# A change to a kernel

A Trainium2 kernel in Tile. Each change is traced through the code before it is run; then its result is given, and at the end why.

## The inputs

From the reference program:

~~~python
D_MODEL = 1024
BATCH = 1
SEQ = 1024
DEPTH = 2
CHUNK = 64
Q_BLOCK = 128
FOX_HEADS = 8
FOX_HEAD_DIM = 64
FOX_WIDTH = FOX_HEADS * FOX_HEAD_DIM
POOL_WINDOWS = (2, 4, 8, 16)
POOL_GROUPS = len(POOL_WINDOWS)
POOL_WIDTH = D_MODEL - FOX_WIDTH
POOL_GROUP_DIM = POOL_WIDTH // POOL_GROUPS
EVEN_IN_WIDTH = 3 * FOX_WIDTH + FOX_HEADS + POOL_WIDTH
LRU_WIDTH = D_MODEL
LRU_HEADS = 4
LRU_HEAD_DIM = LRU_WIDTH // LRU_HEADS
CONV_WIDTH = 4
LRU_C = 8.0
D_FF = -(-8 * D_MODEL // (3 * 256)) * 256
RMS_EPS = 1e-6
DEPTH_2 = 1
MLSTM_HEADS = 4
MLSTM_WIDTH = D_MODEL
MLSTM_HEAD_DIM = MLSTM_WIDTH // MLSTM_HEADS
MLSTM_CHUNK = 128
S5_WIDTH = D_MODEL // 2
S5_GROUP = 16
S5_GROUPS = S5_WIDTH // S5_GROUP
S5_STATE = 64
DT_MIN = 0.001
DT_MAX = 0.1
N_BRANCHES = 2
NORM_EPS = 1e-6
IN_TOTAL = 3 * MLSTM_WIDTH + 2 * MLSTM_HEADS + 2 * S5_WIDTH + N_BRANCHES * D_MODEL
_first_inputs = second_inputs
_narrow_inputs = second_inputs
_drawn_inputs = setup_inputs
def setup_inputs(seed=0):
    out = dict(first_inputs(seed))
    for name, value in second_inputs(seed + 1).items():
        if name != "x":
            out[name + "_2"] = value
    return out
def setup_inputs(seed=0):
    import zlib
    import numpy as np
    out = dict(_drawn_inputs(seed))
    spreads = {}
    factors = {'od_b_a': 22.238, 'od_b_x': 8.0, 'b_i_2': 3.681, 'b_glu_2': 2.885}
    for name, (base, spread) in spreads.items():
        noise = np.random.default_rng([zlib.crc32(name.encode()), seed]).standard_normal(out[name].shape)
        drawn = base * np.exp(spread * noise) if base else spread * noise
        out[name] = __import__('jax').numpy.asarray(drawn.astype(out[name].dtype))
    for name, factor in factors.items():
        out[name] = (out[name] * factor).astype(out[name].dtype)
    return out
~~~

## The kernel

This version passes the check below. Parts that the changes do not touch are left out, as marked.

~~~python
from contextlib import ExitStack
import numpy as np
import concourse.bass as bass
import concourse.tile as tile
from concourse import mybir
from concourse._compat import with_exitstack
from concourse.masks import make_identity
F32 = mybir.dt.float32
F32R = mybir.dt.float32r
BF16 = mybir.dt.bfloat16
AF = mybir.ActivationFunctionType
ALU = mybir.AluOpType
AX = mybir.AxisListType
PSUM = bass.MemoryType.PSUM
D = 1024
NT = 8
T = 512
NH = 2
FFT = 22
EPS = 1e-6
NEG = -1e30
GATE, UP, DOWN = 0, 22, 0
I32 = mybir.dt.int32
PI = 3.141592653589793
MAGIC = 12582912.0
# ... lines 26 to 36 stand in the diff
        self.dp = P("dram", space=bass.MemoryType.DRAM)
        c = self.cp
        self.ident = c.tile([128, 128], F32, name="ident")
        make_identity(nc, self.ident)
        self.ones2 = c.tile([128, 2], F32, name="ones2")
        nc.vector.memset(self.ones2, 1.0)
        self.pv = c.tile([128, io["pv"].shape[1]], F32, name="pvt")
        nc.sync.dma_start(self.pv, io["pv"])
# ... lines 45 to 73 stand in the diff
    def t2(self, name, shape=(128, T), dt=F32, tag="t2", bufs=None):
        return self._t(shape, dt, tag, bufs or self.nt2, name)
    def small(self, name, shape, dt=F32, bufs=2):
        return self._t(shape, dt, name, bufs, name)
    def ps(self, name, shape=(128, T), dt=F32):
        return self.pp.tile(list(shape), dt, tag="ps", bufs=3, name=name)
    def pa(self, name, shape=(128, T), dt=F32):
        return self.pp.tile(list(shape), dt, tag="pa", bufs=3, name=name)
    def pn(self, name, shape=(128, T), dt=F32):
        return self.pp.tile(list(shape), dt, tag="pn", bufs=2, name=name)
# ... lines 84 to 95 stand in the diff
    def mm3(self, ps, sp, xs, ks=None, wk0=0):
        nc = self.nc
        n = len(xs)
        for k in range(n):
            h, l = sp[:, 0, wk0 + k], sp[:, 1, wk0 + k]
            nc.tensor.matmul(ps, h, xs[k][:, 0], start=k == 0, stop=False)
            nc.tensor.matmul(ps, h, xs[k][:, 1], start=False, stop=False)
            nc.tensor.matmul(ps, l, xs[k][:, 0], start=False, stop=k == n - 1)
    def split(self, src, name, scale=1.0, dst=None):
        nc = self.nc
        t = dst if dst is not None else self.t4(name)
        nc.scalar.activation(t[:, 0], src, AF.Copy, scale=scale)
        if scale == 1.0:
            nc.vector.tensor_tensor(t[:, 1], src, f(t[:, 0]), ALU.subtract)
        else:
            nc.vector.scalar_tensor_tensor(t[:, 1], src, scale, f(t[:, 0]), ALU.mult, ALU.subtract)
        return t
    def sumsq(self, xs):
        acc = None
        for x in xs:
            for i in range(2):
                acc = self.sumsq_step(acc, x[:, i])
        return acc
    def sumsq_step(self, acc, src):
        nc = self.nc
        q = self.t2("sq", tag="sq", bufs=2)
        nc.scalar.activation(q, src, AF.Square)
        if acc is not None:
            nc.vector.tensor_tensor(q, q, acc, ALU.add)
        return q
    def colsum(self, ss):
        pst = self.pn("sst")
# ... lines 128 to 138 stand in the diff
        nc.vector.reciprocal(r, s)
        t = self.small("nt", [128, 4])
        nc.vector.tensor_tensor(t, v, r, ALU.mult)
        nc.vector.tensor_tensor(t, t, r, ALU.mult)
        nc.vector.tensor_scalar(t, t, -0.5, 1.5, ALU.mult, ALU.add)
        nc.vector.tensor_tensor(r, r, t, ALU.mult)
        return r
    def bcast(self, r):
        pb = self.pn("rb")
        for b in range(4):
            self.nc.tensor.transpose(pb[:, 128 * b:128 * b + 128], r[:, b:b + 1].to_broadcast([128, 128]), self.ident)
        return pb
    def norm_steps(self, x, r, gname, gi, out):
        nc = self.nc
        pb = self.bcast(r)
        for k in range(NT):
            hf = self.t2("hf", tag="hf", bufs=2)
            nc.vector.scalar_tensor_tensor(hf, x[k // 2][:, k % 2], self.col(gname, gi * NT + k), pb, ALU.mult, ALU.mult)
            xs = self.t4("xs")
            nc.scalar.activation(xs[:, 0], hf, AF.Copy)
            nc.gpsimd.tensor_tensor(xs[:, 1], hf, f(xs[:, 0]), ALU.subtract)
            out.append(xs)
            yield
    def norm_apply(self, x, r, gname, gi):
        out = []
        self.drain(self.norm_steps(x, r, gname, gi, out))
        return out
    def finish_steps(self, h, m, ss, gname, gi, stats=True):
# ... lines 167 to 169 left out
        rs = self.rstd(ss, 1.0 / D)
        yield
        pb = self.bcast(rs)
        x, s2 = self.x[h], None
        for k in range(NT):
# ... lines 175 to 178 left out
            if stats:
                s2 = self.sumsq_step(s2, xa)
# ... lines 181 to 186 left out
    def finished(self):
        self.drain(self.fin)
    def x_spill(self, h):
        self.store_x(self.xres[h], self.x[h])
        self.x[h] = None
    def x_back(self, h):
        self.x[h] = self.load_x(self.xres[h])
    def proj_out(self, w, xs):
        nc = self.nc
        m, ss = [], None
        for c in range(4):
            mt = self.t4("m", dt=F32)
            for i, sp in enumerate(self.wpair(w, c)):
                ps = self.ps("po")
                self.mm3(ps, sp, xs)
                nc.scalar.activation(mt[:, i], ps, AF.Copy)
                ss = self.sumsq_step(ss, mt[:, i])
            m.append(mt)
        return m, ss
    def ffn(self, xs, l, hook=None, groups=(6, 6, 4, 6)):
        nc, io = self.nc, self.io
        m = [self.t4("macc", dt=F32) for _ in range(4)]
        ss = None
        g0 = 0
        for gi, gn in enumerate(groups):
            hid = []
            for j in range(g0, g0 + gn, 2):
                for i in range(2):
                    pg = self.ps("pg")
                    self.mm3(pg, self.wtile(io["wg"][l, j + i]), xs)
                    th = self.t2("th")
# ... lines 218 to 224 left out
            nb = self.start(hook()) if hook and gi == len(groups) - 1 else None
            for c in range(4):
                for i, sp in enumerate(self.wpair(io["wd"][l], c, slice(g0, g0 + gn))):
                    pd = self.ps("pd")
                    self.mm3(pd, sp, hid)
                    dst = m[c][:, i]
# ... lines 231 to 234 left out
                    if gi == len(groups) - 1:
                        ss = self.sumsq_step(ss, dst)
                    self.tick()
            if nb:
                self.drain(nb)
# ... lines 240 to 248 left out
    def store_x(self, dst, x):
        for k in range(4):
            self.nc.sync.dma_start(dst[256 * k:256 * k + 256].rearrange("(i p) t -> p i t", p=128), x[k])
# ... lines 252 to 255 left out
        nc.scalar.activation(e, e, AF.Exp, scale=-1.0)
# ... lines 257 to 272 left out
        sp = self.log1p_exp(lam, [128, NT])
# ... lines 274 to 286 left out
    def conv4(self, ps, wname, bname, k, halo, first, last, name):
        nc = self.nc
        w = lambda i: self.col(wname, i * NT + k)
        y = self.t2(name)
        nc.scalar.activation(y, ps, AF.Identity, scale=w(3), bias=self.col(bname, k))
        for i in range(3):
            s = 3 - i
            nc.vector.scalar_tensor_tensor(y[:, s:], ps[:, :T - s], w(i), y[:, s:], ALU.mult, ALU.add)
            if not first:
                nc.vector.scalar_tensor_tensor(y[:, :s], halo[:, i:], w(i), y[:, :s], ALU.mult, ALU.add)
        if not last:
            nc.vector.tensor_copy(halo, ps[:, T - 3:])
        return y
    def gelu2(self, ps, name, shape=(128, T)):
# ... lines 301 to 305 left out
        nc.scalar.activation(t, t, AF.Tanh, scale=0.7978845608028654)
# ... lines 307 to 310 left out
        for i, sp in enumerate(self.wpair(self.io["od_in"], 4 + hd)):
# ... lines 312 to 320 left out
        for sp in self.wpair(self.io["od_in"], hd):
# ... lines 322 to 348 left out
        nc.scalar.activation(e, e, AF.Sqrt, scale=0.25)
# ... lines 350 to 386 left out
    def xs_store(self, xs, h):
        for k in range(NT):
            self.nc.sync.dma_start(self.xsd[h][:, k], f(xs[k]))
    def xs_load(self, h):
        out = []
        for k in range(NT):
            t = self.t4("xs")
            self.nc.sync.dma_start(f(t), self.xsd[h][:, k])
            out.append(t)
        return out
    def wcols(self, src, name, nk=8, n=8):
        nc = self.nc
        raw = self.small(name + "r", [128, nk, n])
        nc.sync.dma_start(raw, src)
        sp = self.small(name, [128, 2, nk, n], F32R)
# ... lines 402 to 411 left out
        sp = self.wcols(w, "w8")
        pf = self.pn("pf")
# ... lines 414 to 416 left out
        pt = self.pn("pft")
# ... lines 418 to 425 left out
        lf = self.log_sigmoid(x, [128, 32])
        pc = self.pn("pc")
        for b in range(4):
            nc.tensor.transpose(pc[:8, 128 * b:128 * b + 128], lf[:, 8 * b:8 * b + 8], self.ident)
        cs = self.t2("cs")
# ... lines 431 to 438 left out
        nc, io = self.nc, self.io
        c0 = h * T
        ps = self.ps("pk")
# ... lines 442 to 454 left out
        ps = self.ps("pq")
# ... lines 456 to 466 left out
        ps = self.ps("pv")
        self.mm3(ps, self.wtile(io["ev_in"][8 + g]), xs)
        vf = self.t2("vf")
        nc.scalar.activation(vf, ps, AF.Copy)
        pt = self.pa("pvt")
# ... lines 472 to 474 left out
        pt = pt.rearrange("p (a d) -> p a d", d=64)
# ... lines 476 to 479 left out
    def attn(self, Q, KV, h, out):
        nc = self.nc
        for e in range(2):
# ... lines 483 to 497 left out
            pt = self.pn("pmt")
            nc.tensor.transpose(pt[:4, :128], mx[:, 0], self.ident)
            nm = self.small("nm", [4, 128], F32R)
# ... lines 501 to 503 left out
        of = self.t2("of")
        pd = self.pn("pden")
        for e in range(2):
            po = self.pn("pout")
            acc = None
            for j in range(n):
                kt, v = KV[j // 4]
                kt, jj = kt[e], j % 4
                t0 = max(0, j - 4 * h) * 128
# ... lines 513 to 521 left out
                P = self.t4("P")[:, :, :w]
# ... lines 523 to 526 left out
                lo = lambda **k: nc.tensor.matmul(po[:64, t0:], vj[:, 0], P[:, 1], **k)
# ... lines 528 to 533 left out
                if acc is None:
                    acc = p
# ... lines 536 to 538 left out
            ac = self.split(acc, "acc")
# ... lines 540 to 552 left out
    def pool(self, xs, h, out):
        nc, io = self.nc, self.io
        pw = self.wtile(io["ev_pw"])
        for c in range(2):
            for i, sp in enumerate(self.wpair(io["ev_in"], 6 + c)):
# ... lines 558 to 570 left out
                s, lo = u, 0
                k = 1
                while k < w:
                    s2 = self.t4("us", [128, T + 16], F32)
# ... lines 575 to 587 left out
                pf = self.t2("pf")
                nc.scalar.activation(pf, pp, AF.Copy, scale=self.col("ev_pool_scale", g))
                out.append(self.split(pf, "pout"))
    def even(self, xs, h):
# ... lines 592 to 594 left out
        for g in range(4):
            for _ in self.attn_proj(xs, g, h):
                self.tick(self.TA)
            self.drain()
            K, Q, v = self.kqv
            KV = []
            if h < NH - 1:
                for i, t in enumerate((K[0], K[1], v)):
                    nc.sync.dma_start(self.kvd[h][g][i], f(t).rearrange("p a b -> p (a b)") if i < 2 else f(t).rearrange("p a l d -> p (a l d)"))
            for hh in range(h):
                t = [self.t4("kl"), self.t4("kl"), self.t4("vl", [128, 8, 2, 64])]
                for i in range(3):
                    nc.sync.dma_start(f(t[i]).rearrange("p a b -> p (a b)") if i < 2 else f(t[i]).rearrange("p a l d -> p (a l d)"), self.kvd[hh][g][i])
                KV.append((t[:2], t[2]))
            KV.append((K, v))
# ... lines 610 to 612 left out
        self.drain()
        return out + pool
    TA = 8
    def setup_b2(self):
        nc, c = self.nc, self.cp
        self.hskip = c.tile([128, NT], F32, name="hskip")
        self.hhg = c.tile([128, NT], F32, name="hhg")
        self.hbglu = c.tile([128, 4], F32, name="hbglu")
        for t, n, w in ((self.hskip, "skip_a_2", 8), (self.hhg, "head_g_2", 8), (self.hbglu, "b_glu_2", 4)):
# ... lines 622 to 634 stand in the diff
        self.s5k = [d([128, 2, 128], F32, name=f"s5k{g}") for g in range(16)]
        self.s5r = [d([128, 2, 256], F32, name=f"s5r{g}") for g in range(16)]
        self.ubd = [d([128, 2, 4, 256], F32, name=f"ubd{k}") for k in range(4)]
        self.yd = [d([128, 4, 256], F32, name=f"yd{k}") for k in range(4)]
        self.oad = [d([128, NT, 2, T], F32, name=f"oad{h}") for h in range(NH)]
        self.xres = [d([D, T], F32, name=f"xres{h}") for h in range(NH)]
        self.rho4 = c.tile([128, 16], F32, name="rho4")
    def exp_acc(self, x):
        nc = self.nc
        S = [128, 16]
        k, r, p = (self.small("sx" + s, S) for s in "krp")
        nc.vector.tensor_scalar(k, x, 1.4426950408889634, -150.0, ALU.mult, ALU.max)
        nc.vector.tensor_scalar(k, k, 130.0, MAGIC, ALU.min, ALU.add)
        nc.vector.tensor_scalar(k, k, MAGIC, None, ALU.subtract)
# ... lines 649 to 656 left out
        ki = self.small("sxi", S, I32)
# ... lines 658 to 669 left out
    def s5_tables(self):
        nc, io = self.nc, self.io
        S = [128, 16]
        V, G = nc.vector, nc.gpsimd
# ... lines 674 to 691 left out
        t0, t1 = sm("t0"), sm("t1")
# ... lines 693 to 702 left out
        cs, sn = sm("cs"), sm("sn")
        nc.scalar.activation(sn, ang, AF.Sin)
        V.scalar_tensor_tensor(t1, ang, -1.0, ang, ALU.mult, ALU.max)
        nc.scalar.activation(cs, t1, AF.Sin, scale=-1.0, bias=self.halfpi)
# ... lines 707 to 732 left out
        qr, qi, den, nr = sm("qr"), sm("qi"), sm("den"), sm("nr")
# ... lines 734 to 749 left out
        for g0 in range(0, 16, GT):
# ... lines 751 to 768 left out
            for gi in range(GT):
# ... lines 770 to 779 left out
                pt = self.pn("s5pt", [128, 2, 128])
# ... lines 781 to 790 left out
                kf = self.t2("s5kf", [128, 128])
# ... lines 792 to 800 left out
        for g0 in range(0, 16, 2):
# ... lines 802 to 805 left out
            for k in range(8):
# ... lines 807 to 810 left out
                G.tensor_tensor(tm[0], R[:, :, 0, s], er, ALU.mult)
                G.tensor_tensor(tm[1], R[:, :, 1, s], ei, ALU.mult)
                G.tensor_tensor(R[:, :, 0, d], tm[0], tm[1], ALU.subtract)
                G.tensor_tensor(tm[0], R[:, :, 0, s], ei, ALU.mult)
                G.tensor_tensor(tm[1], R[:, :, 1, s], er, ALU.mult)
                G.tensor_tensor(R[:, :, 1, d], tm[0], tm[1], ALU.add)
                if k % 2:
                    yield
            for i in range(2):
                nc.sync.dma_start(self.s5r[g0 + i], R[:, i])
            yield
    def s5_in(self, xs, h):
        nc, io = self.nc, self.io
        for c in range(2):
            for i, sp in enumerate(self.wpair(io["w2_in"], 12 + c)):
                ps = self.ps("pub")
                self.mm3(ps, sp, xs)
                v = ps.rearrange("p (b j) -> p j b", j=4)
                u = self.t4("ub", [128, 2, 4, 128])
# ... lines 830 to 835 stand in the diff
        for gt in range(16):
            k, q = gt // 4, 32 * (gt % 4)
            UW = self.t4("s5UW", [128, 2, 512])
# ... lines 839 to 843 left out
            RM = self.t4("s5RM", [128, 2, 2, 256], F32)
            R, m3 = RM[:, 0], RM[:, 1]
            nc.sync.dma_start(R, self.s5r[gt])
            yield
            px = self.pn("s5px", [128, 2, 256])
# ... lines 849 to 852 left out
            co = R[:, 0:1].to_broadcast([128, 2, 256])
            si = R[:, 1:2].to_broadcast([128, 2, 256])
            mp = self.t4("s5mp", [128, 2, 2, 256], F32)
# ... lines 856 to 872 left out
            OK = self.t4("s5OK", [128, 2, 512])
# ... lines 874 to 877 left out
            yield
            py = self.pn("s5py", [128, 256])
            mm = nc.tensor.matmul
            mm(py, K[:, 0], U[:, 0], start=True, stop=False)
            mm(py, K[:, 0], U[:, 1], start=False, stop=False)
            mm(py, K[:, 1], U[:, 0], start=False, stop=False)
            for c in range(2):
                mm(py, O[:, c, 0], s[:, c, 0], start=False, stop=False)
                mm(py, O[:, c, 0], s[:, c, 1], start=False, stop=False)
                mm(py, O[:, c, 1], s[:, c, 0], start=False, stop=c == 1)
            y = self.gelu2(py, "s5y", [128, 256])
            for i in range(4):
                nc.sync.dma_start(self.yd[k][q:q + 32, i], y[32 * i:32 * i + 32])
            yield
    def mgates(self, xs, h):
# ... lines 893 to 1006 stand in the diff
            sb = slice(t0, t0 + 128)
            px = self.pa("mpx")[:, :w]
            for e in range(2):
                mm(px, ks[e][:, 0, sb], qs[e][:, 0, t0:], start=e == 0, stop=False)
# ... lines 1011 to 1105 stand in the diff
        yn, ys = [], []
        for k in range(4):
            t = self.t2("y5", [128, 4, 128])
            nc.sync.dma_start(t, self.yd[k][:, :, 128 * h:128 * h + 128])
            y = self.t2("y5n")
            G.tensor_scalar(y.rearrange("p (b i) -> p i b", i=4), t, 1.0, 0.0, ALU.mult, ALU.add)
            yn.append(y)
            ys.append(self.split(y, "y5s", 0.5))
        yb = []
        for c in range(2):
            wz = self.wpair(io["w2_in"], 14 + c)
            wg = self.wpair(io["w2_glu"], c)
            for i in range(2):
                k = 2 * c + i
                ps = self.ps("pzb")
                self.mm3(ps, wz[i], xs)
                z = self.t2("zb")
                nc.scalar.activation(z, ps, AF.Tanh, scale=0.5)
                V.scalar_tensor_tensor(z, z, 1.0, ps, ALU.add, ALU.mult)
                pg = self.ps("pgl")
                self.mm3(pg, wg[i], ys)
                t = self.t2("glu")
                nc.scalar.activation(t, pg, AF.Tanh, scale=0.5, bias=self.hbglu[:, k:k + 1])
# ... lines 1129 to 1134 stand in the diff
            pr = []
            for i in range(2):
                ps = self.ps("pg1")
                self.mm3(ps, w1[i], xs)
                t = self.t2("g1")
                nc.scalar.activation(t, ps, AF.Tanh, scale=0.5)
                pa = self.ps("pya")
# ... lines 1142 to 1147 stand in the diff
                self.mm3(ps, w2[i], xs)
                t = self.t2("g2")
                nc.scalar.activation(t, ps, AF.Tanh, scale=0.5)
                pb = self.ps("pyb")
                self.mm3(pb, wb[i], yb)
# ... lines 1153 to 1186 stand in the diff
        self.x, self.r = [None, None], [None, None]
        def load(h):
            self.x[h] = self.load_x(io["x"][:, h * T:h * T + T])
        def norm(h, gname, gi, out):
            return self.norm_steps(self.x[h], self.r[h], gname, gi, out)
        def first(h):
            load(h)
            t = self.x[h]
            return self.norm_apply(t, self.rstd(self.sumsq(t), 1.0 / D), "mix_pre_g", 0)
        xs[0] = first(0)
        for h in range(NH):
# ... lines 1198 to 1200 left out
            else:
                self.finished()
                xs[0] = self.norm_apply(self.x[0], self.r[0], "ffn_pre_g", 0)
            m, ss = self.proj_out(io["ev_out"], y)
            load(h)
            self.finish(h, m, ss, "mix_post_g", 0)
        def ffn(l, h, g, groups=(6, 6, 4, 6)):
# ... lines 1208 to 1211 left out
            m, ss = self.ffn(xs[h], l, hook, groups)
# ... lines 1213 to 1216 left out
        bg = self.start(self.s5_tables())
# ... lines 1218 to 1221 left out
        self.drain(bg)
        y, st = [[], []], {}
        for h in range(NH):
            for hd in range(4):
                if hd or not h:
                    self.odd_conv(xs[h], h, hd, st)
                    self.odd_gate(xs[h], hd, st)
                if h == 0 and hd == 1:
                    self.finished()
                    xs[1] = []
                    nb = self.start(norm(1, "mix_pre_g", 1, xs[1]))
                self.odd_rec(h, hd, st, y[h])
            if h == 0:
                self.drain(nb)
                self.x_spill(1)
                st = {}
                self.odd_conv(xs[1], 1, 0, st)
                self.odd_gate(xs[1], 0, st)
            else:
                self.finished()
                xs[0] = self.norm_apply(self.x[0], self.r[0], "ffn_pre_g", 1)
                self.x_spill(0)
            m, ss = self.proj_out(io["od_out"], y[h])
            self.x_back(h)
            self.finish(h, m, ss, "mix_post_g", 1)
        ffn(1, 0, ("ffn_pre_g", 1))
# ... lines 1248 to 1261 stand in the diff
    net.setup_l0()
    net.setup_l1()
    net.setup_b2()
    net.run(out)
def _blocks(w, c=128):
    k, n = w.shape
    return np.ascontiguousarray(w.reshape(k // 128, 128, n // c, c).transpose(2, 1, 0, 3))
def _pack(vecs):
    cols, m, o = [], {}, 0
    for name, v in vecs:
        a = np.asarray(v).reshape(-1, 128).T
        cols.append(a); m[name] = o; o += a.shape[1]
    return np.ascontiguousarray(np.concatenate(cols, 1)), m
def _layout(i):
# ... lines 1276 to 1278 left out
    V = [(n, a[n]) for n in ("mix_pre_g", "mix_post_g", "ffn_pre_g", "ffn_post_g", "ev_pool_scale", "od_conv_w", "od_conv_b", "od_b_a", "od_b_x", "od_lam",
         "norm_pre_g_2", "conv_w_2", "conv_b_2", "head_g_2", "skip_a_2", "b_glu_2", "norm_post_g_2")]
# ... lines 1281 to 1289 left out
    st = np.stack
# ... lines 1291 to 1302 left out
def kernel(**inputs):
# ... lines 1304 to 1308 left out
    arrays, io = {}, {"pvmap": pvmap}
    for name, a in lay.items():
        arrays[f"in_{name}_dram"] = a
        io[name] = nc.dram_tensor(f"in_{name}_dram", a.shape, mybir.dt.from_np(a.dtype), kind="ExternalInput").ap()
# ... lines 1313 to 1317 left out
~~~

## The check

Each version is built for the chip and then run in the instruction-level simulator with its race detector on. The run must end, and the outputs must be finite and agree with the reference within bounds. A version can fail by a data race, a semaphore race, a deadlock, NaN or inf, wrong values, a read of memory that it has not written, or a refusal by the build. The simulator fills memory that was never written with NaN and refuses most reads of bytes that still belong to an earlier tile. Tile gives a tile its slot at its first write; tiles of one tag take their slots in the order in which the code first writes them, while other ready work may be reordered; a deadlock over slots is found when the kernel is built.

## Change 1, to the kernel above

~~~diff
--- before.py
+++ after.py
@@ -26,11 +26,11 @@
 def f(ap):
     return ap.bitcast(F32)
 class Model:
-    def __init__(self, ctx, tc, io, slots=29, nraw=3, nwsp=4, nt2=14):
+    def __init__(self, ctx, tc, io, slots=30, nwsp=5, nt2=14):
         self.tc, self.nc, self.io = tc, tc.nc, io
         nc = self.nc
         P = lambda name, bufs=1, **k: ctx.enter_context(tc.tile_pool(name=name, bufs=bufs, **k))
-        self.nslots, self.nraw, self.nwsp, self.nt2 = slots, nraw, nwsp, nt2
+        self.nslots, self.nwsp, self.nt2 = slots, nwsp, nt2
         self.cp = P("const")
         self.p = P("work")
         self.pp = P("psum", space=PSUM)
@@ -45,29 +45,37 @@
         self.setup()
     bg = ()
     def tick(self, n=1):
-        for g in list(self.bg):
-            for _ in range(n):
-                if next(g, StopIteration) is StopIteration:
-                    self.bg.remove(g)
+        for e in list(self.bg):
+            e[2] += n * e[1]
+            while e[2] >= 1:
+                e[2] -= 1
+                if next(e[0], self) is self:
+                    self.bg.remove(e)
                     break
     def drain(self, g=None):
         if g is None:
             while self.bg:
                 self.tick()
-        else:
-            for _ in g:
-                pass
-            if g in self.bg:
-                self.bg.remove(g)
-    def start(self, g):
-        self.bg = list(self.bg) + [g]
+            return
+        for _ in g:
+            pass
+        self.bg = [e for e in self.bg if e[0] is not g]
+    def start(self, g, rate=1):
+        self.bg = list(self.bg) + [[g, rate, 0]]
         return g
     def setup(self):
         pass
     def col(self, name, k, n=1):
         o = self.io["pvmap"][name] + k
         return self.pv[:, o:o + n]
+    usage = None
     def _t(self, shape, dt, tag, bufs, name):
+        if self.usage is not None:
+            import math
+            self.usage.setdefault("_names", {})[name] = tag
+            b = math.prod(shape[1:]) * (2 if dt == BF16 else 4)
+            o = self.usage.get(tag, (0, 0))
+            self.usage[tag] = (max(o[0], b), bufs)
         return self.p.tile(list(shape), dt, tag=tag, bufs=bufs, name=name)
     def t4(self, name, shape=(128, 2, T), dt=F32R):
         return self._t(shape, dt, "t4", self.nslots, name)
@@ -84,12 +92,11 @@
     def wtile(self, src):
         nc = self.nc
         nk = src.shape[1]
-        raw = self.p.tile([128, 8, 128], F32, tag="raw", bufs=self.nraw, name="raw")
-        nc.sync.dma_start(raw[:, :nk], src)
         sp = self.p.tile([128, 2, 8, 128], F32R, tag="wsp", bufs=self.nwsp, name="wsp")
-        s = raw[:, :nk]
-        nc.gpsimd.tensor_scalar(sp[:, 0, :nk], s, 1.0, 0.0, ALU.mult, ALU.add)
-        nc.vector.tensor_tensor(sp[:, 1, :nk], s, f(sp[:, 0, :nk]), ALU.subtract)
+        lo = f(sp[:, 1, :nk])
+        nc.sync.dma_start(lo, src)
+        nc.gpsimd.tensor_scalar(sp[:, 0, :nk], lo, 1.0, 0.0, ALU.mult, ALU.add)
+        nc.vector.tensor_tensor(sp[:, 1, :nk], lo, f(sp[:, 0, :nk]), ALU.subtract)
         return sp
     def wpair(self, arr, c, ks=slice(None)):
         return [self.wtile(arr[2 * c + i][:, ks]) for i in range(2)]
@@ -128,11 +135,14 @@
         for b in range(4):
             self.nc.tensor.matmul(pst[:, 2 * b:2 * b + 2], ss[:, 128 * b:128 * b + 128], self.ones2, start=True, stop=True)
         return pst
-    def rstd(self, ss, inv_n, eps=EPS):
+    def rstd(self, ss, inv_n, eps=None):
         nc = self.nc
         pst = self.colsum(ss)
         v = self.small("nv", [128, 4])
-        nc.vector.tensor_scalar(v, pst[:, 0:8:2], inv_n, eps, ALU.mult, ALU.add)
+        if eps is None:
+            nc.vector.tensor_scalar(v, pst[:, 0:8:2], inv_n, EPS, ALU.mult, ALU.add)
+        else:
+            nc.vector.scalar_tensor_tensor(v, pst[:, 0:8:2], inv_n, eps, ALU.mult, ALU.add)
         s = self.small("nsq", [128, 4])
         nc.scalar.activation(s, v, AF.Sqrt)
         r = self.small("nr", [128, 4], bufs=4)
@@ -622,13 +632,11 @@
             nc.vector.tensor_scalar(t, self.col(n, 0, w), 0.5, None, ALU.mult)
         self.c_halo = c.tile([128, NT, 3], F32, name="c_halo")
         self.m_carry = c.tile([4, 1], F32, name="m_carry")
-        self.ncol = c.tile([128, 4, 2, 2], F32R, name="ncol")
-        self.ones_r = c.tile([128, 128], F32R, name="ones_r")
-        nc.vector.memset(f(self.ones_r), 1.0)
+        self.ncol = c.tile([128, 4, 2, 2], F32, name="ncol")
         self.halfpi = c.tile([128, 1], F32, name="halfpi")
         nc.vector.memset(self.halfpi, PI / 2)
         d = self.dp.tile
-        self.mrow = [d([4, 3, T], F32, name=f"mrow{h}") for h in range(NH)]
+        self.mrow = [d([4, 2, T], F32, name=f"mrow{h}") for h in range(NH)]
         self.cst = [d([128, 2, 2, 256], F32, name=f"cst{i}") for i in range(4)]
         self.s5w = [d([128, 2, 2, 128], F32, name=f"s5w{g}") for g in range(16)]
         self.s5o = [d([128, 2, 2, 128], F32, name=f"s5o{g}") for g in range(16)]
@@ -830,6 +838,7 @@
                 nc.scalar.activation(u[:, 0], v, AF.Copy)
                 nc.vector.tensor_tensor(u[:, 1], v, f(u[:, 0]), ALU.subtract)
                 nc.sync.dma_start(self.ubd[2 * c + i][:, :, :, 128 * h:128 * h + 128], f(u))
+                self.tick(3)
     def s5_main(self):
         nc = self.nc
         V, G = nc.vector, nc.gpsimd
@@ -893,114 +902,166 @@
         nc = self.nc
         V = nc.vector
         x = self.rows8(xs, self.io["w2_if"], self.col("b_if_2", 0)[:8])
+        yield
         x3 = x.rearrange("p (b e) -> p b e", e=8)
         lf = self.log_sigmoid(x3[:, :, 4:8], [128, 4, 4])
         ig = self.small("mig", [128, 4, 4])
         V.tensor_copy(ig, x3[:, :, 0:4])
-        pf, pi = self.pn("mpf"), self.pn("mpi")
+        yield
+        pf = self.pn("mpf")
         for b in range(4):
-            s = slice(128 * b, 128 * b + 128)
-            nc.tensor.transpose(pf[:4, s], lf[:, b], self.ident)
-            nc.tensor.transpose(pi[:4, s], ig[:, b], self.ident)
+            nc.tensor.transpose(pf[:4, 128 * b:128 * b + 128], lf[:, b], self.ident)
         cb = self.t2("mcb")
         V.tensor_tensor_scan(cb[:4], self.ones2[:4, :1].to_broadcast([4, T]), pf[:4], 0.0, ALU.mult, ALU.add)
+        yield
+        pi = self.pn("mpi")
+        for b in range(4):
+            nc.tensor.transpose(pi[:4, 128 * b:128 * b + 128], ig[:, b], self.ident)
         A = self.t2("mA")
         V.tensor_tensor(A[:4], pi[:4], cb[:4], ALU.subtract)
+        M = self.t2("mM")
+        V.tensor_tensor_scan(M[:4], A[:4], A[:4], -3.0e38 if h == 0 else self.m_carry, ALU.max, ALU.max)
+        nm = self.t2("mnm")
+        V.scalar_tensor_tensor(nm[:4], cb[:4], -1.0, M[:4], ALU.mult, ALU.subtract)
+        yield
         pa = self.pn("mpa")
         for b in range(4):
-            nc.tensor.transpose(pa[:, 4 * b:4 * b + 4], A[:4, 128 * b:128 * b + 128], self.ident[:4, :4])
+            for i, t in enumerate((A, nm)):
+                nc.tensor.transpose(pa[:, 16 * i + 4 * b:16 * i + 4 * b + 4], t[:4, 128 * b:128 * b + 128], self.ident[:4, :4])
+        pa = pa[:, :32].rearrange("p (i b e) -> p i b e", i=2, e=4)
         ac = self.small("macol", [128, 4, 4])
-        V.tensor_copy(ac, pa[:, :16].rearrange("p (b e) -> p b e", e=4))
-        M = self.t2("mM")
-        V.tensor_tensor_scan(M[:4], A[:4], A[:4], -3.0e38 if h == 0 else self.m_carry, ALU.max, ALU.max)
+        V.tensor_copy(ac, pa[:, 0])
+        em = self.small("mem", [128, 4, 4])
+        nc.scalar.activation(em, pa[:, 1], AF.Exp)
         rows = self.t4("mrows", [4, 2, T], F32)
         V.tensor_scalar(rows[:, 0], M[:4], -1.0, None, ALU.mult)
-        V.scalar_tensor_tensor(rows[:, 1], cb[:4], -1.0, M[:4], ALU.mult, ALU.subtract)
         if h:
-            V.tensor_scalar(A[:4], M[:4], -1.0, self.m_carry, ALU.mult, ALU.add)
-            nc.sync.dma_start(self.mrow[h][:, 2], A[:4])
+            V.tensor_scalar(rows[:, 1], M[:4], -1.0, self.m_carry, ALU.mult, ALU.add)
         else:
+            V.tensor_copy(rows[:, 1], rows[:, 0])
             V.tensor_tensor(self.m_carry, cb[:4, T - 1:], M[:4, T - 1:], ALU.add)
-        nc.sync.dma_start(self.mrow[h][:, :2], rows)
-        return ac
-    def mhead(self, xs, ac, hd, h):
+        nc.sync.dma_start(self.mrow[h], rows)
+        self.mg = (ac, em)
+    def mconv(self, xs, h, hd):
+        nc = self.nc
+        c2, cs, us = [], [], []
+        for i, sp in enumerate(self.wpair(self.io["w2_in"], hd)):
+            k = 2 * hd + i
+            ps = self.ps("mpu")
+            self.mm3(ps, sp, xs)
+            us.append(self.split(ps, "mus"))
+            y = self.conv4(ps, "conv_w_2", "conv_b_2", k, self.c_halo[:, k], h == 0, h == NH - 1, "mc")
+            th = self.t2("mth")
+            nc.scalar.activation(th, y, AF.Tanh, scale=0.5)
+            nc.vector.scalar_tensor_tensor(y, th, 1.0, y, ALU.add, ALU.mult)
+            c2.append(y)
+            cs.append(self.split(y, "mcs", 0.5))
+            self.tick()
+        return dict(c2=c2, cs=cs, us=us)
+    def mout(self, xs, hd, st):
+        st["o"] = []
+        for sp in self.wpair(self.io["w2_in"], 8 + hd):
+            ps = self.ps("mpo")
+            self.mm3(ps, sp, xs)
+            th = self.t2("mto")
+            self.nc.scalar.activation(th, ps, AF.Tanh, scale=0.5)
+            st["o"].append(th)
+            self.tick()
+    def mz(self, xs, hd, st):
+        st["z"] = []
+        for sp in self.wpair(self.io["w2_in"], 4 + hd):
+            ps = self.ps("mpz")
+            self.mm3(ps, sp, xs)
+            th = self.t2("mtz")
+            self.nc.scalar.activation(th, ps, AF.Tanh, scale=0.5)
+            self.nc.vector.scalar_tensor_tensor(th, th, 1.0, ps, ALU.add, ALU.mult)
+            st["z"].append(th)
+            self.tick()
+    def mattn(self, h, hd, st):
         nc, io = self.nc, self.io
-        V, G = nc.vector, nc.gpsimd
-        rb = self.t4("mrb", [128, 2, T], F32)
-        nc.sync.dma_start(rb, self.mrow[h][hd:hd + 1, 0:2].to_broadcast([128, 2, T]))
+        V, G, mm = nc.vector, nc.gpsimd, nc.tensor.matmul
+        ac, em = self.mg
+        c2, cs, us = st["c2"], st["cs"], st["us"]
+        rb = self.t2("mrb")
+        nc.sync.dma_start(rb, self.mrow[h][hd:hd + 1, 0].to_broadcast([128, T]))
+        wqkv = self.wpair(io["w2_qkv"], hd)
         if h:
             it = self.t2("mit")
-            nc.sync.dma_start(it, self.mrow[h][hd, 2:3].to_broadcast([128, T]))
+            nc.sync.dma_start(it, self.mrow[h][hd:hd + 1, 1].to_broadcast([128, T]))
             nc.scalar.activation(it, it, AF.Exp)
             C = self.t4("mC", [128, 2, 2, 256])
             nc.sync.dma_start(f(C), self.cst[hd])
-        c2, cs, us = [], [], []
-        for i, sp in enumerate(self.wpair(io["w2_in"], hd)):
-            k = 2 * hd + i
-            ps = self.ps("mpu")
-            self.mm3(ps, sp, xs)
-            y = self.conv4(ps, "conv_w_2", "conv_b_2", k, self.c_halo[:, k], h == 0, h == NH - 1, "mc")
-            us.append(self.split(ps, "mus"))
-            th = self.t2("mth")
-            nc.scalar.activation(th, y, AF.Tanh, scale=0.5)
-            V.scalar_tensor_tensor(y, th, 1.0, y, ALU.add, ALU.mult)
-            c2.append(y)
-            cs.append(self.split(y, "mcs", 0.5))
-            self.tick()
-        wqkv = self.wpair(io["w2_qkv"], hd)
-        qs, qi, ks = [], [], []
-        kf, vf = [], []
+        yield
+        qs, qi, ks, qf, kf, vf = [], [], [], [], [], []
         for i in range(2):
-            ps = self.ps("mpq")
+            ps = self.pa("mpq")
             self.mm3(ps, wqkv[i], cs, wk0=0)
             qs.append(self.split(ps, "mqs"))
             if h:
-                qf = self.t2("mqf")
-                V.tensor_tensor(qf, ps, it, ALU.mult)
-                qi.append(self.split(qf, "mqi"))
+                qf.append(self.t2("mqf"))
+                V.tensor_tensor(qf[i], ps, it, ALU.mult)
+                qi.append(self.split(qf[i], "mqi"))
+            yield
         for i in range(2):
-            ps = self.ps("mpk")
+            ps = self.pa("mpk")
             self.mm3(ps, wqkv[i], cs, wk0=2)
             ks.append(self.split(ps, "mks", 0.0625))
             if not h:
-                t = self.t2("mkf")
-                nc.scalar.activation(t, ps, AF.Copy, scale=0.0625)
-                kf.append(t)
+                kf.append(self.t2("mkf"))
+                nc.scalar.activation(kf[i], ps, AF.Copy, scale=0.0625)
+            yield
+        for i in range(2):
+            ps = self.pa("mpv")
+            self.mm3(ps, wqkv[i], us, wk0=4)
+            vf.append(self.t2("mvf"))
+            nc.scalar.activation(vf[i], ps, AF.Copy)
+            yield
+        def turned(src, p, name):
+            pt = self.pa(name, [128, 2, 256])
+            for b in range(2):
+                for i in range(2):
+                    s = 256 * p + 128 * b
+                    nc.tensor.transpose(pt[:, b, 128 * i:128 * i + 128], src[i][:, s:s + 128], self.ident)
+            return pt
+        vs, kw, kacc = [], [], None
         if not h:
-            kw, kacc = self.mkeys(hd, kf, ac, rb)
-        self.tick()
-        for i in range(2):
-            ps = self.ps("mpv")
-            self.mm3(ps, wqkv[i], us, wk0=4)
-            t = self.t2("mvf")
-            nc.scalar.activation(t, ps, AF.Copy)
-            vf.append(t)
-        vs = []
-        for b in range(4):
-            pt = self.pa("mpt", [128, 256])
-            for i in range(2):
-                nc.tensor.transpose(pt[:, 128 * i:128 * i + 128], vf[i][:, 128 * b:128 * b + 128], self.ident)
-            v = self.t2("mv", [128, 2, 256], F32R)
-            vs.append(self.split(pt, "mv", dst=v))
+            ws = self.small("mws", [128, 4])
+            nc.scalar.activation(ws, ac[:, :, hd], AF.Exp, bias=rb[:, T - 1:])
+            for p in range(2):
+                pt = turned(kf, p, "mkt")
+                t = self.t2("mkw", [128, 2, 256])
+                for b in range(2):
+                    nc.scalar.activation(t[:, b], pt[:, b], AF.Copy, scale=ws[:, 2 * p + b:2 * p + b + 1])
+                kw.append(self.split(t, "mkws", dst=self.t4("mkws", [128, 2, 2, 256])))
+                if p:
+                    G.tensor_tensor(kacc, kacc, t, ALU.add)
+                else:
+                    kacc = t
+                yield
+        for p in range(2):
+            pt = turned(vf, p, "mvt")
+            vs.append(self.split(pt, "mv", dst=self.t4("mv", [128, 2, 2, 256])))
+            yield
         if not h:
-            self.mstate(hd, kw, kacc, vs)
-        self.tick()
-        pd = self.pn("mpd")
-        pnum = [self.ps("mpn") for _ in range(2)]
-        mm = nc.tensor.matmul
-        if h:
-            for d in range(2):
-                s = slice(128 * d, 128 * d + 128)
-                for e in range(2):
-                    mm(pnum[d], C[:, e, 0, s], qi[e][:, 0], start=e == 0, stop=False)
-                    mm(pnum[d], C[:, e, 0, s], qi[e][:, 1], start=False, stop=False)
-                    mm(pnum[d], C[:, e, 1, s], qi[e][:, 0], start=False, stop=False)
-            nb = lambda e, l: self.ncol[:, hd, e, l:l + 1].to_broadcast([128, 128])
+            C = self.t4("mCw", [128, 2, 2, 256])
             for e in range(2):
-                mm(pd, nb(e, 0), qi[e][:, 0], start=e == 0, stop=False)
-                mm(pd, nb(e, 0), qi[e][:, 1], start=False, stop=False)
-                mm(pd, nb(e, 1), qi[e][:, 0], start=False, stop=False)
-        acc = None
+                s = slice(128 * e, 128 * e + 128)
+                pc = self.pa("mpc", [128, 256])
+                for b in range(4):
+                    k, v = kw[b // 2][:, :, b % 2, s], vs[b // 2][:, :, b % 2]
+                    mm(pc, k[:, 0], v[:, 0], start=b == 0, stop=False)
+                    mm(pc, k[:, 0], v[:, 1], start=False, stop=False)
+                    mm(pc, k[:, 1], v[:, 0], start=False, stop=b == 3)
+                self.split(pc, "mC", dst=C[:, e])
+                yield
+            pn = self.pn("mpnn", [128, 2, 2])
+            for e in range(2):
+                for b in range(2):
+                    mm(pn[:, e], kacc[:, b, 128 * e:128 * e + 128], self.ones2, start=b == 0, stop=b == 1)
+            V.tensor_copy(self.ncol[:, hd], pn)
+            nc.sync.dma_start(self.cst[hd], f(C))
+            yield
+        S, acc = [], None
         for j in range(4):
             t0 = 128 * j
             w = T - t0
@@ -1011,95 +1072,64 @@
                 mm(px, ks[e][:, 0, sb], qs[e][:, 1, t0:], start=False, stop=False)
                 mm(px, ks[e][:, 1, sb], qs[e][:, 0, t0:], start=False, stop=e == 1)
             dm = self.t2("mdm")[:, :w]
-            nc.scalar.activation(dm, rb[:, 0, t0:], AF.Exp, bias=ac[:, j, hd:hd + 1])
+            nc.scalar.activation(dm, rb[:, t0:], AF.Exp, bias=ac[:, j, hd:hd + 1])
             G.affine_select(dm[:, :128], dm[:, :128], pattern=[[1, 128]], compare_op=ALU.is_ge, fill=0.0, base=0, channel_multiplier=-1)
             V.tensor_tensor(dm, px, dm, ALU.mult)
-            S = self.t4("mS")[:, :, :w]
-            nc.scalar.activation(S[:, 0], dm, AF.Copy)
-            V.tensor_tensor(S[:, 1], dm, f(S[:, 0]), ALU.subtract)
-            for d in range(2):
-                s = slice(128 * d, 128 * d + 128)
-                st = j == 0 and not h
-                mm(pnum[d][:, t0:], vs[j][:, 0, s], S[:, 0], start=st, stop=False)
-                mm(pnum[d][:, t0:], vs[j][:, 0, s], S[:, 1], start=False, stop=False)
-                mm(pnum[d][:, t0:], vs[j][:, 1, s], S[:, 0], start=False, stop=j == 3)
+            if j < 3:
+                s2 = self.t4("mS")
+            st2 = s2[:, :, :w] if j < 3 else s2[:, :, 256:384]
+            nc.scalar.activation(st2[:, 0], dm, AF.Copy)
+            V.tensor_tensor(st2[:, 1], dm, f(st2[:, 0]), ALU.subtract)
+            S.append(st2)
             if acc is None:
                 acc = dm
             else:
                 G.tensor_tensor(acc[:, t0:], acc[:, t0:], dm, ALU.add)
-            self.tick()
-        ap = self.split(acc, "macc")
-        mm(pd, self.ones_r, ap[:, 0], start=not h, stop=False)
-        mm(pd, self.ones_r, ap[:, 1], start=False, stop=True)
-        rc = self.t2("mrc")
-        nc.scalar.activation(rc, pd, AF.Abs)
-        nc.scalar.activation(rb[:, 1], rb[:, 1], AF.Exp)
-        V.tensor_tensor(rc, rc, rb[:, 1], ALU.max)
-        V.reciprocal(rc, rc)
-        hn = []
+            yield
+        hn, ss = [], None
+        for d in range(2):
+            s = slice(128 * d, 128 * d + 128)
+            po = self.pa("mpn")
+            if h:
+                for e in range(2):
+                    mm(po, C[:, e, 0, s], qi[e][:, 0], start=e == 0, stop=False)
+                    mm(po, C[:, e, 0, s], qi[e][:, 1], start=False, stop=False)
+                    mm(po, C[:, e, 1, s], qi[e][:, 0], start=False, stop=False)
+            for j in range(4):
+                v = vs[j // 2][:, :, j % 2, s]
+                o = po[:, 128 * j:]
+                mm(o, v[:, 0], S[j][:, 0], start=j == 0 and not h, stop=False)
+                mm(o, v[:, 0], S[j][:, 1], start=False, stop=False)
+                mm(o, v[:, 1], S[j][:, 0], start=False, stop=j == 3)
+            t = self.t2("mh")
+            V.scalar_tensor_tensor(t, st["o"][d], 1.0, po, ALU.add, ALU.mult)
+            hn.append(t)
+            ss = self.sumsq_step(ss, t)
+            yield
+        pd = self.pn("mpd", [128, 4, 2])
+        for b in range(4):
+            s = slice(128 * b, 128 * b + 128)
+            mm(pd[:, b], acc[:, s], self.ones2, start=True, stop=not h)
+            if h:
+                for e in range(2):
+                    mm(pd[:, b], qf[e][:, s], self.ncol[:, hd, e], start=False, stop=e == 1)
+        w = self.small("mw", [128, 4])
+        nc.scalar.activation(w, pd[:, :, 0], AF.Abs)
+        V.tensor_tensor(w, w, em[:, :, hd], ALU.max)
+        V.tensor_tensor(w, w, w, ALU.mult)
+        V.tensor_scalar(w, w, EPS, 1e-36, ALU.mult, ALU.max)
+        yield
+        yield
+        rs = self.rstd(ss, 0.25 / 256, w)
+        yield
+        pb = self.bcast(rs)
         for i in range(2):
-            t = self.t2("mh")
-            V.tensor_tensor(t, pnum[i], rc, ALU.mult)
-            hn.append(t)
-        ss = None
-        for i, sp in enumerate(self.wpair(io["w2_in"], 8 + hd)):
-            ps = self.ps("mpo")
-            self.mm3(ps, sp, xs)
-            th = self.t2("mto")
-            nc.scalar.activation(th, ps, AF.Tanh, scale=0.5)
-            V.scalar_tensor_tensor(hn[i], th, 1.0, hn[i], ALU.add, ALU.mult)
-            ss = self.sumsq_step(ss, hn[i])
-            self.tick()
-        pb = self.bcast(self.rstd(ss, 0.25 / 256))
-        out = []
-        for i, sp in enumerate(self.wpair(io["w2_in"], 4 + hd)):
             k = 2 * hd + i
             V.scalar_tensor_tensor(hn[i], hn[i], self.hhg[:, k:k + 1], pb, ALU.mult, ALU.mult)
             V.scalar_tensor_tensor(hn[i], c2[i], self.hskip[:, k:k + 1], hn[i], ALU.mult, ALU.add)
-            ps = self.ps("mpz")
-            self.mm3(ps, sp, xs)
-            th = self.t2("mtz")
-            nc.scalar.activation(th, ps, AF.Tanh, scale=0.5)
-            V.scalar_tensor_tensor(th, th, 1.0, ps, ALU.add, ALU.mult)
-            V.tensor_tensor(th, th, hn[i], ALU.mult)
-            out.append(self.split(th, "moa", 0.5))
-            self.tick()
-        return out
-    def mkeys(self, hd, kf, ac, rb):
-        nc = self.nc
-        G = nc.gpsimd
-        ws = self.small("mws", [128, 4])
-        nc.scalar.activation(ws, ac[:, :, hd], AF.Exp, bias=rb[:, 0, T - 1:])
-        kw, acc = [], None
-        for b in range(4):
-            pt = self.pa("mkt", [128, 256])
-            for i in range(2):
-                nc.tensor.transpose(pt[:, 128 * i:128 * i + 128], kf[i][:, 128 * b:128 * b + 128], self.ident)
-            t = self.t2("mkw", [128, 256])
-            nc.scalar.activation(t, pt, AF.Copy, scale=ws[:, b:b + 1])
-            kw.append(self.split(t, "mkws", dst=self.t2("mkws", [128, 2, 256], F32R)))
-            if acc is None:
-                acc = t
-            else:
-                G.tensor_tensor(acc, acc, t, ALU.add)
-        return kw, acc
-    def mstate(self, hd, kw, acc, vs):
-        nc = self.nc
-        V = nc.vector
-        C = self.t4("mCw", [128, 2, 2, 256])
-        for e in range(2):
-            s = slice(128 * e, 128 * e + 128)
-            pc = self.pa("mpc", [128, 256])
-            for b in range(4):
-                nc.tensor.matmul(pc, kw[b][:, 0, s], vs[b][:, 0], start=b == 0, stop=False)
-                nc.tensor.matmul(pc, kw[b][:, 0, s], vs[b][:, 1], start=False, stop=False)
-                nc.tensor.matmul(pc, kw[b][:, 1, s], vs[b][:, 0], start=False, stop=b == 3)
-            self.split(pc, "mC", dst=C[:, e])
-            pn = self.pn("mpnn", [128, 2])
-            nc.tensor.matmul(pn, acc[:, s], self.ones2, start=True, stop=True)
-            nc.scalar.activation(self.ncol[:, hd, e, 0:1], pn[:, :1], AF.Copy)
-            V.tensor_tensor(self.ncol[:, hd, e, 1:2], pn[:, :1], f(self.ncol[:, hd, e, 0:1]), ALU.subtract)
-        nc.sync.dma_start(self.cst[hd], f(C))
+            V.tensor_tensor(hn[i], st["z"][i], hn[i], ALU.mult)
+            nc.sync.dma_start(self.oad[h][:, k], f(self.split(hn[i], "moa", 0.5)))
+            yield
     def merge(self, xs, oa, h):
         nc, io = self.nc, self.io
         V, G = nc.vector, nc.gpsimd
@@ -1129,6 +1159,7 @@
                 V.scalar_tensor_tensor(t, t, 1.0, yn[k], ALU.add, ALU.mult)
                 V.tensor_tensor(t, t, z, ALU.mult)
                 yb.append(self.split(t, "yb", 0.125))
+                self.tick()
         out = []
         for c in range(4):
             w1, wa = self.wpair(io["w2_in"], 16 + c), self.wpair(io["w2_ao"], c)
@@ -1142,6 +1173,7 @@
                 self.mm3(pa, wa[i], oa)
                 V.scalar_tensor_tensor(t, t, 1.0, pa, ALU.add, ALU.mult)
                 pr.append(t)
+                self.tick()
             w2, wb = self.wpair(io["w2_in"], 20 + c), self.wpair(io["w2_bo"], c)
             for i in range(2):
                 ps = self.ps("pg2")
@@ -1153,34 +1185,58 @@
                 V.scalar_tensor_tensor(t, t, 1.0, pb, ALU.add, ALU.mult)
                 V.tensor_tensor(t, t, pr[i], ALU.add)
                 out.append(self.split(t, "mrg", 0.5))
+                self.tick()
         return out
-    def block2(self, xs_fn, dst):
+    def block2(self, xsA, norm, dst):
         io = self.io
-        xs = [None, None]
+        xs = [xsA, []]
+        self.s5_in(xs[0], 0)
+        self.xs_store(xs[0], 0)
+        st = self.mconv(xs[0], 0, 0)
+        g = self.start(self.mgates(xs[0], 0))
+        self.mout(xs[0], 0, st)
+        self.finished()
+        nb = self.start(norm(xs[1]), 4)
+        self.mz(xs[0], 0, st)
+        self.drain(nb)
+        self.x_spill(1)
+        self.s5_in(xs[1], 1)
+        self.xs_store(xs[1], 1)
+        self.drain(g)
+        self.start(self.s5_main(), 1.5)
         for h in range(NH):
-            xs[h] = xs_fn(h)
-            self.s5_in(xs[h], h)
-            if h:
-                self.xs_store(xs[h], h)
-        self.start(self.s5_main())
-        for h in range(NH):
-            if h:
-                xs[h] = self.xs_load(h)
-            ac = self.mgates(xs[h], h)
             for hd in range(4):
-                for i, t in enumerate(self.mhead(xs[h], ac, hd, h)):
-                    self.nc.sync.dma_start(self.oad[h][:, 2 * hd + i], f(t))
+                self.start(self.mattn(h, hd, st), 3)
+                new = None
+                if "o" not in st:
+                    self.mout(xs[h], hd, st)
+                if hd < 3:
+                    new = self.mconv(xs[h], h, hd + 1)
+                if "z" not in st:
+                    self.mz(xs[h], hd, st)
+                if hd == 3 and h == 0:
+                    xs[1] = self.xs_load(1)
+                    g = self.start(self.mgates(xs[1], 1))
+                    new = self.mconv(xs[1], 1, 0)
+                    self.drain(g)
+                st = new
+        self.drain()
+        for h in (1, 0):
+            if h == 0:
+                xs[0] = self.xs_load(0)
             oa = []
             for k in range(NT):
-                self.drain() if k == 0 else None
                 oa.append(self.t4("oa"))
                 self.nc.sync.dma_start(f(oa[k]), self.oad[h][:, k])
             mg = self.merge(xs[h], oa, h)
+            if h == 0:
+                self.finished()
+                self.store_x(dst[:, T:], self.x[1])
             m, ss = self.proj_out(io["w2_o"], mg)
             self.x_back(h)
             self.finish(h, m, ss, "norm_post_g_2", 0, stats=False)
-            self.finished()
-            self.store_x(dst[:, h * T:h * T + T], self.x[h])
+        self.finished()
+        self.store_x(dst[:, :T], self.x[0])
     def run(self, out):
         io = self.io
         xs = [None, None]
@@ -1248,14 +1304,7 @@
         self.x_spill(1)
         ffn(1, 1, ("norm_pre_g_2", 0))
         self.x_spill(0)
-        def second(h):
-            if h == 0:
-                return xs[0]
-            self.finished()
-            xs[1] = self.norm_apply(self.x[1], self.r[1], "norm_pre_g_2", 0)
-            self.x_spill(1)
-            return xs[1]
-        self.block2(second, out)
+        self.block2(xs[0], lambda o: norm(1, "norm_pre_g_2", 0, o), out)
 @with_exitstack
 def tile_model(ctx: ExitStack, tc: tile.TileContext, io, out):
     net = Model(ctx, tc, io)
~~~

### Trace

1. The diff, in order.
- `Model.__init__`: `t4` 29 to 30 slots, `wsp` 4 to 5, `raw` gone, `nt2=14` kept.
- `tick`/`drain`/`start`: entries `[g, rate, credit]`.
- `_t`: optional `usage` record, off.
- `wtile`: DMA lands in `sp[:, 1]`, split in place.
- `rstd`: `eps` may be a [128,4] tensor.
- `setup_b2`: `ncol` F32, `ones_r` gone, `mrow` [4,2,T].
- `s5_in`, `merge`: extra ticks.
- `mgates`: a generator; returns through `self.mg`.
- `mhead`/`mkeys`/`mstate` become `mconv`, `mout`, `mz` and generator `mattn`, using tags `t2`, `t4`, `pa`, `pn`.
- `block2`: new order, up to two `mattn` live beside `s5_main`; `run` passes a lambda.

2. SBUF space. `t4` adds 4096 B, `wsp` adds 2·8·128·4 = 8192 B, `raw` gives back 3·4096 = 12288 B: net zero. `ones_r` returns 512 B; `mem` and `mw` are a few dozen bytes per buffer, two buffers each. The new total is no larger.

3. `wtile`. Is the raw weight overwritten before both reads? GpSimd reads `lo` and writes `sp[:, 0]`; VectorE then reads `lo` and writes `sp[:, 1]`, the same elements at the same addresses. The subtract reads `sp[:, 0]`, so it follows GpSimd. Equal-address, two-input fp32 work has no shifted overlap.

4. Scheduler in Python. `next(e[0], self) is self` marks exhaustion, and `drain(g)` filters by identity. Rate 3 gives exactly three `next` calls per tick. `drain()` ends when the list empties.

5. `mgates`. For h=0, `rows[:, 1]` gets a copy of `rows[:, 0]`, so the DMA of `rows` reads only written bytes. `m_carry` is written there and read for h=1 after `self.drain(g)`. `mattn(0,3)` takes `self.mg` at its first step, in the `mout` tick, before `mgates(xs[1], 1)` starts.

6. Could `st["o"]` or `st["z"]` be indexed too early? For h=1 the yields are 1 setup, 2 q, 2 k, 2 v, 2 v-turns, 4 S, 2 output, 1, 1, 1; `st["z"][0]` is in step 19. `mz` finishes its second append before tick 6, which ends at step 18. The `o` list is filled by tick 2, step 6, and read at step 14. No index error.

7. `t4` at the first overlap. With `xs` 8, the two generators and the next conv, `mattn` work peaks near 27; the `s5_main` share is partly in left-out lines. That total cannot be formed exactly, so nothing rests on it.

8. `t2`, 14 slots. Before the loop, head 0 owns `c2` 2, `o` 2, `z` 2: six, all read only in `mattn(0,0)` from step 19 on. At hd=0, `mout` and `mz` are skipped because both keys exist, so only `mconv` ticks, twice. Its two `y` tiles for head 1 give 8. `mattn(0,0)` does steps 1 to 6 there: `mrb`, `mkf` 2, `mvf` 1, total 12.

9. hd=1 starts `mattn(0,1)` beside it. `mout` writes `mto`: 13. Tick: head 0 step 7 writes `mvf` number 2: 14. Step 8 needs `mkw`, a fifteenth. Does that already stop it? The last reads of `kf` are the p=1 transposes into a `pa` tile, which need no `t2` tile. They are ready work and may move ahead, freeing two. `mkw` p=0 (`kacc`) stays, p=1 goes after its split and add: 13. Head 1 step 1 writes `mrb`: 14. The second `mto` gets room when head 0's `vf` is transposed early. So no stop yet: 13 live.

10. Next tick: head 0 runs steps 10 to 12 with no `t2` tile; head 1 runs steps 4 to 6. Step 4 writes `mkf[0]`: 14. Step 5 needs `mkf[1]`; only head 0's `kacc` can go, through the `ones2` matmuls of step 14, if these are moved ahead. Grant it: again 14, namely head 0 `c2` 2, `o` 2, `z` 2, `rb` 1 and head 1 `c2` 2, `o` 2, `rb` 1, `kf` 2. Step 6 then writes `vf[0]`, a fifteenth.

11. Which of the fourteen can be released without a later `t2` tile?
- Head 0 `o`: read by `V.scalar_tensor_tensor(t, st["o"][d], ...)`, whose `t` is a new `mh` in `t2`. `z` and `c2` follow `hn`.
- Either `rb`: its remaining reads write `mdm`, a new `t2` tile.
- Head 1 `c2`, `o`: same as head 0.
- Head 1 `kf`: transposes into `mkt`, a `pa` tile. This is the only escape, as in step 9.

12. Can `mkt` of head 1 get a `pa` slot? The tag has `bufs=3`, first written in program order. The first `mpv` of head 1 is held, since its evacuation writes the blocked `vf[0]`. Next, head 0 step 13 `mpc` passes through `t4` and leaves. Step 15 `mpx` is held: `V.tensor_tensor(dm, px, dm, ALU.mult)` needs `dm`, a later `t2` tile. Head 1 step 7 takes the third slot for the second `mpv`, whose evacuation writes `vf[1]`, also later in `t2`. `mkt` comes fourth. So `vf[0]` waits for `kf`, `kf` waits for `mkt`, and `mkt` waits for `mpv` or `mpx`, which wait for `t2` tiles behind `vf[0]`: a closed circle.

13. Was a holder counted too many? `conv4` makes `y = self.t2(name)`, tag `t2`; `mto`, `mtz`, `mrb`, `mkf`, `mvf` all use the default tag and `bufs or self.nt2` = 14. The `s5_main` temporaries only add demand. Nothing drains `mattn(0,0)` before `mattn(0,1)` starts.

14. Remaining places. `wsp`: `merge` keeps four tiles of five. `pd` groups run one after another in disjoint columns of one bank, each finished before the next start, so clearing written-bits loses nothing. `rstd` with `w`: PSUM is one input and `w` is in SBUF. The `eps` scaling follows w², matching the unnormalised numerator.

15. Weighing. Values and ordering close wherever printed. Demand on `t2` exceeds 14 at head 1's first `vf`, even granting every early release, and the circle goes through `pa`. It is fixed by program order and would be met at build. The expected result is a slot deadlock; the remaining doubt is the hand count of live tiles.

Verdict before the run: it deadlocks (chance of passing: 24 in 100).

### Result

The version deadlocked.

~~~text
DeadlockException: Deadlock detected!
Tile mvf_19100 (needed by I-19101, InstActivation from kernel.py::1017) is waiting for a slot of tag 't2' of pool 'work' (bufs=14); all of that tag's slots are held by mc_18203, mc_18259, mc_18721, mc_18799, mkf_19079, mkf_19091, mrb_18741, mrb_18958, mto_18304, mto_18370, mto_18902, mto_19013, mtz_18429, mtz_18489.
Tile mkt_19208 (needed by I-19209, InstMatmult from kernel.py::1024) is waiting for a slot of tag 'pa' of pool 'psum' (bufs=3); all of that tag's slots are held by mpv_19093, mpv_19197, mpx_19183.
Tile mpz_19506 (needed by I-19507, InstMatmult from kernel.py::108) is waiting for a slot of tag 'ps' of pool 'psum' (bufs=3); all of that tag's slots are held by mpu_19110, mpu_19231, mpz_19383.
Tile wsp_19875 (needed by I-19876, InstDMACopy from kernel.py::97) is waiting for a slot of tag 'wsp' (without tag= or offset=, a tile's tag is its name) of pool 'work' (bufs=5); all of that tag's slots are held by wsp_19379, wsp_19637, wsp_19641, wsp_19734, wsp_19738.
If the tiles on a line above must be live at the same time, raise bufs= for their tag or give some of them another tag.
  line 1363, in kernel: with tile.TileContext(nc) as tc:
~~~

## Why change 1 failed

Another version passed the same check. Against the failing version (the hunks that bear on the fault; 5 others are left out):

~~~diff
--- before.py
+++ after.py
@@ -26,11 +26,11 @@
 def f(ap):
     return ap.bitcast(F32)
 class Model:
-    def __init__(self, ctx, tc, io, slots=30, nwsp=5, nt2=14):
+    def __init__(self, ctx, tc, io, slots=29, nraw=2, nwsp=4, nt2=16):
         self.tc, self.nc, self.io = tc, tc.nc, io
         nc = self.nc
         P = lambda name, bufs=1, **k: ctx.enter_context(tc.tile_pool(name=name, bufs=bufs, **k))
-        self.nslots, self.nwsp, self.nt2 = slots, nwsp, nt2
+        self.nslots, self.nraw, self.nwsp, self.nt2 = slots, nraw, nwsp, nt2
         self.cp = P("const")
         self.p = P("work")
         self.pp = P("psum", space=PSUM)
@@ -951,7 +944,7 @@
             self.mm3(ps, sp, xs)
             us.append(self.split(ps, "mus"))
             y = self.conv4(ps, "conv_w_2", "conv_b_2", k, self.c_halo[:, k], h == 0, h == NH - 1, "mc")
-            th = self.t2("mth")
+            th = self.t2("mth", tag="hf", bufs=2)
             nc.scalar.activation(th, y, AF.Tanh, scale=0.5)
             nc.vector.scalar_tensor_tensor(y, th, 1.0, y, ALU.add, ALU.mult)
             c2.append(y)
@@ -1013,7 +1006,7 @@
         for i in range(2):
             ps = self.pa("mpv")
             self.mm3(ps, wqkv[i], us, wk0=4)
-            vf.append(self.t2("mvf"))
+            vf.append(self.t2("mvf", tag="hf", bufs=2))
             nc.scalar.activation(vf[i], ps, AF.Copy)
             yield
         def turned(src, p, name):
@@ -1187,6 +1180,7 @@
                 out.append(self.split(t, "mrg", 0.5))
                 self.tick()
         return out
+    TH = 18
     def block2(self, xsA, norm, dst):
         io = self.io
         xs = [xsA, []]
@@ -1197,16 +1191,18 @@
         self.mout(xs[0], 0, st)
         self.finished()
         nb = self.start(norm(xs[1]), 4)
-        self.mz(xs[0], 0, st)
         self.drain(nb)
         self.x_spill(1)
         self.s5_in(xs[1], 1)
         self.xs_store(xs[1], 1)
         self.drain(g)
         self.start(self.s5_main(), 1.5)
+        a = b = ()
         for h in range(NH):
             for hd in range(4):
-                self.start(self.mattn(h, hd, st), 3)
+                units = 2 * ("o" not in st) + 2 + 2 * (hd < 3 or h == 0)
+                self.drain(a)
+                a, b = b, self.start(self.mattn(h, hd, st), self.TH / units)
                 new = None
                 if "o" not in st:
                     self.mout(xs[h], hd, st)
~~~

The message names the 14 `t2` holders: four `mc`, four `mto`, two `mtz`, two `mrb` and two `mkf`. `mvf_19100` would be the fifteenth.

They are head 0's `c2`, `o`, `z` and `rb` (7), and head 1's `c2`, `o`, `rb` and `kf` (7). `self.start(self.mattn(h, hd, st), 3)` starts head 1 while head 0 still needs its inputs for its last steps.

Head 1's `kf` leaves only through transposes into `mkt`. `pa` is full with two `mpv` and one `mpx`. The first `mpv` is evacuated into the blocked `mvf`. The others are evacuated through `vf[1]` and `mdm`, which are later tiles of `t2`. The circle closes. The full `ps` and `wsp` lines are likely knock-on waits.

The rule is that tiles of one tag get slots in the code order of their first writes and a tile keeps its slot until its last use, read or write. It comes from the check's text and the message.

The repair gives `nt2=16`, moves `mvf` and `mth` to tag `hf`, and makes `z` after `self.start`. It also paces by `self.TH / units` and calls `self.drain(a)`, which bounds the overlap at two. The fault already arises with two heads live, so that bound alone does not touch it; with `mvf` in `hf`, the first `mpv` no longer waits for a `t2` slot, which opens the printed circle. Which edit alone would suffice is not run.

On a chip. The build stops while the instructions are being ordered, so no program exists and nothing reaches a chip.

The trace in hindsight. The forecast was right. Steps 10 to 12 decided it, and their 14 holders and three `pa` tiles match the message.

Step 1, "up to two `mattn` live": false. Eight ticks give `mattn(0,0)` 24 steps, and it ends on the 26th, so three are live when `mattn(0,2)` starts.

Step 8, "all read only in mattn(0,0)": false. `mconv` also reads `c2`, in `self.split(y, "mcs", 0.5)`.

Step 11, "its remaining reads write `mdm`": false for head 1's `rb`. It is also read as `bias=rb[:, T - 1:]`, writing `mws`. It stays held by `mdm` all the same.

Step 7 rested on left-out lines. The result settles the doubt about step 13's hand count.

To carry over. When a head's work becomes a generator that overlaps the next head's, list the live tiles of each shared tag at every step in first-write order. Then check whether each early release needs a slot of a second tag whose holders wait on the first.
